# A change to a kernel

A Trainium2 kernel in Tile. Each change is traced through the code before it is run; then its result is given, and at the end why.

## The inputs

From the reference program:

~~~python
D_MODEL = 1024
BATCH = 1
SEQ = 1024
DEPTH = 1
CHUNK = 64
D_MIX = D_MODEL
LRU_WIDTH = D_MIX // 4
LRU_HEADS = 4
LRU_HEAD_DIM = LRU_WIDTH // LRU_HEADS
CONV_WIDTH = 4
LRU_C = 8.0
FOX_WIDTH = D_MIX // 2
FOX_HEAD_DIM = 64
FOX_HEADS = FOX_WIDTH // FOX_HEAD_DIM
Q_BLOCK = 128
RWKV_WIDTH = D_MIX - LRU_WIDTH - FOX_WIDTH
RWKV_HEAD_DIM = 64
RWKV_HEADS = RWKV_WIDTH // RWKV_HEAD_DIM
DECAY_RANK = 32
AAA_RANK = 32
GATE_RANK = 64
N_GROUPS = 4
EXPERTS_PER_GROUP = 4
N_EXPERTS = N_GROUPS * EXPERTS_PER_GROUP
TOP_K = 2
D_EXPERT = 256
NORM_EPS = 1e-6
GN_EPS = 64e-5
LRU_COLS = 2 * LRU_WIDTH
FOX_COLS = 3 * FOX_WIDTH + FOX_HEADS
RWKV_COLS = 3 * RWKV_WIDTH + DECAY_RANK + AAA_RANK + GATE_RANK
D_IN = LRU_COLS + FOX_COLS + RWKV_COLS
kernel_name = 'hybrid_rglru_fox_rwkv7_hiermoe'
~~~

## The kernel

This version passes the check below. Parts that the changes do not touch are left out, as marked.

~~~python
import math
from contextlib import ExitStack
import numpy as np
import concourse.bass as bass
import concourse.tile as tile
from concourse import mybir
from concourse._compat import with_exitstack
F32 = mybir.dt.float32
F16 = mybir.dt.float16
BF16 = mybir.dt.bfloat16
I32 = mybir.dt.int32
AF = mybir.ActivationFunctionType
ALU = mybir.AluOpType
AX = mybir.AxisListType
PSUM = bass.MemoryType.PSUM
DRAM = bass.MemoryType.DRAM
IOA = bass.IndirectOffsetOnAxis
P = 128
S = 1024
D = 1024
NT = S // P
NK = D // P
CH = 64
NCH = S // CH
NE = 16
CAP = 192
EPS = 1e-6
GN_EPS = 64e-5
# ... lines 29 to 34 stand in the diff
_c = 0
for _n, _w in (("mu", 7), ("w0", 2), ("a0", 2), ("kk", 2), ("ka", 2), ("rk", 2), ("lng", 2), ("lnb", 2),
               ("cw", 8), ("cb", 2), ("ba", 2), ("bx", 2), ("lam", 2), ("lg", 2), ("fg", 4), ("g1", 8)):
    PV[_n] = _c
    _c += _w
NPV = _c
BR = {}
_c = 0
for _n, _w in (("g2", 1024), ("fb", 8), ("qn", 64), ("kn", 64), ("gb", 4), ("eb", 16)):
# ... lines 44 to 48 left out
for _n, _w in (("id", 128), ("m0", 192), ("m1", 192), ("tri", 128), ("ones", 128), ("stri", 128), ("tin", 512),
               ("hb", 128), ("b2", 2), ("si", 64), ("iota", 256), ("mq", 128), ("mk", 128), ("tokid", 8),
# ... lines 51 to 55 left out
def hybrid_layer(ctx: ExitStack, tc: tile.TileContext, d, out, dbg=None, stop=99):
    nc = tc.nc
    V, A, G, PE = nc.vector, nc.scalar, nc.gpsimd, nc.tensor
    cnt = [0]
    def T(pool, shape, dt, tag, bufs=None):
        cnt[0] += 1
        kw = {} if bufs is None else {"bufs": bufs}
        return pool.tile(shape, dt, tag=tag, name=f"{tag}_{cnt[0]}", **kw)
    def pool(name, side=None, bufs=1, **kw):
        return tc.tile_pool(name=name, bufs=bufs, side=side, reuse_waits="tile", **kw)
    def dump(name, ap):
        if dbg is not None and name in dbg:
            nc.sync.dma_start(dbg[name], ap)
# ... lines 69 to 79 left out
    py = ctx.enter_context(pool("py"))
    psA = opnp("psA", "right")
    psH = opnp("psH")
    pd = ctx.enter_context(tc.tile_pool(name="pd", bufs=1, space=DRAM))
    def PA():
        return T(psA, [P, 1024], F32, "pa", bufs=2)
# ... lines 86 to 90 left out
    pw = opn("pw")
    pa4 = opn("pa4")
    hT = [T(ph, [P, 2, NK, 512], F16, f"h{k}") for k in range(2)]
    px = opn("px", "right")
    def wload(src):
        st = T(pw, [P, NK, P], F32, "wst", bufs=3)
        nc.sync.dma_start(st, src)
        return st
# ... lines 99 to 108 left out
    def C(n):
        return cf[:, CF[n][0]:CF[n][1]]
    def vec(n, i=0):
        return pv[:, PV[n] + i:PV[n] + i + 1]
    ident = C("id")
# ... lines 114 to 117 left out
    lrw = T(pc, [P, 256], F32, "lrw")
    nc.sync.dma_start(lrw, d["lrw"])
# ... lines 120 to 124 left out
    V.tensor_copy(id16, ident)
    mqb = T(pc, [P, P], BF16, "mqb")
    V.tensor_copy(mqb, C("mq"))
    mkb = T(pc, [P, P], BF16, "mkb")
    V.tensor_copy(mkb, C("mk"))
    idb = T(pc, [P, P], BF16, "idb")
    V.tensor_copy(idb, ident)
    smask = T(pc, [P, NCH, CH], F16, "smask")
    G.memset(smask, 1.0)
    G.memset(smask[:, :, 0:1], 0.0)
    epsb = T(pc, [P, 4], F32, "epsb")
    G.memset(epsb[:, 0:1], EPS)
    G.memset(epsb[:, 1:2], EPS * WS * WS)
    G.memset(epsb[:, 2:3], GN_EPS)
    G.memset(epsb[:, 3:4], 0.0)
    A.activation(epsb[:, 3:4], epsb[:, 3:4], AF.Sqrt)
# ... lines 141 to 148 left out
    def split(src, hi, lo, scale=1.0, eng_hi=None):
        A.activation(hi, src, AF.Copy, scale=scale)
        V.scalar_tensor_tensor(lo, src, scale, hi, op0=ALU.mult, op1=ALU.subtract)
    def inv_sqrt(dst, src, scale, bias, tmp):
        A.activation(tmp, src, AF.Sqrt, scale=scale, bias=bias)
        V.reciprocal(dst, tmp)
    def softplus(dst, u, n, pl, pin=False):
        au = T(pl, [P, n], F32, "sp_a")
        V.tensor_scalar(au, u, -1.0, None, op0=ALU.mult)
        V.tensor_tensor(au, au, u, op=ALU.max)
        e = T(pl, [P, n], F32, "sp_e")
        ex_ = A.activation(e, au, AF.Exp, scale=-1.0)
# ... lines 161 to 163 left out
        V.tensor_scalar(den, e, 2.0, None, op0=ALU.add)
        V.reciprocal(den, den)
        z = T(pl, [P, n], F32, "sp_z")
        V.tensor_tensor(z, e, den, op=ALU.mult)
        z2 = T(pl, [P, n], F32, "sp_z2")
        V.tensor_tensor(z2, z, z, op=ALU.mult)
# ... lines 170 to 174 left out
        V.tensor_tensor(acc, acc, z, op=ALU.mult)
        V.tensor_scalar(den, u, 0.0, None, op0=ALU.max)
        V.tensor_tensor(dst, den, acc, op=ALU.add)
    ss = T(px, [P, NT], F32, "ss1")
    rs = T(px, [P, NT], F32, "rs1")
    for q in range(4):
        dgs = []
        for t in (2 * q, 2 * q + 1):
            xn = T(px, [P, D], F32, "xn", bufs=2)
            A.activation(xn, xts[t], AF.Square, accum_out=ss[:, t:t + 1])
            tm = T(px, [P, 1], F32, "rt", bufs=2)
            inv_sqrt(rs[:, t:t + 1], ss[:, t:t + 1], 1.0 / D, epsb[:, 0:1], tm)
            dg = T(px, [P, P], F32, "dg", bufs=4)
            V.tensor_scalar(dg, ident, rs[:, t:t + 1], None, op0=ALU.mult)
            dgs.append(dg)
        for k2 in range(4):
# ... lines 191 to 196 left out
            for j in range(2):
                k = 2 * k2 + j
                tl = slice((q % 2) * 256, (q % 2) * 256 + 256)
                A.activation(hT[q // 2][:, 0, k, tl], ps[:, j * 256:(j + 1) * 256], AF.Copy, scale=vec("g1", k))
                V.scalar_tensor_tensor(hT[q // 2][:, 1, k, tl], ps[:, j * 256:(j + 1) * 256], vec("g1", k),
                                       hT[q // 2][:, 0, k, tl], op0=ALU.mult, op1=ALU.subtract)
    cls("px", "psH")
    psR = opnp("psR")
    cws = T(pa4, [P, 8], F32, "cws")
    V.tensor_scalar(cws, pv[:, PV["cw"]:PV["cw"] + 8], 1.0 / WS, None, op0=ALU.mult)
    lu = T(pa4, [P, 2], F32, "lu")
    V.tensor_scalar(lu, pv[:, PV["lam"]:PV["lam"] + 2], -1.0, None, op0=ALU.mult)
    spl = T(pa4, [P, 2], F32, "spl")
    softplus(spl, lu, 2, pa4, True)
    p8 = T(pa4, [P, 2], F32, "p8")
    V.tensor_scalar(p8, spl, 8.0, None, op0=ALU.mult)
    m8 = T(pa4, [P, 2], F32, "m8")
    V.tensor_scalar(m8, spl, -8.0, None, op0=ALU.mult)
    def inproj_T(i):
        st = wsts.pop(i) if i in wsts else wload(d["wt"][i])
        w = T(pw, [P, 2, NK, P], F16, "w16", bufs=2)
        split(st, w[:, 0], w[:, 1], WS)
        ps = PA()
        for k in range(NK):
            for wi, hi in ((0, 0), (0, 1), (1, 0)):
# ... lines 222 to 227 stand in the diff
        V.scalar_tensor_tensor(dst[:, 1:], ps[:, 0:S - 1], mu2[:, i:i + 1], dst[:, 1:], op0=ALU.mult, op1=ALU.add)
    pr = opn("pr", "right")
    def RA():
        return T(psR, [P, 1024], F32, "ra", bufs=1)
    def RB():
        return T(psR, [P, 512], F32, "rb", bufs=2)
    def Q(shape=None, dt=F32, bufs=NQ):
        return T(pr, shape or [P, S], dt, "q4", bufs=bufs)
    kri = T(pr, [P, NCH, 3, CH], F32, "kri")
    G.tensor_copy(kri[0:64, :, 1, :], ident[0:64, 0:64].unsqueeze(1).to_broadcast([64, NCH, CH]))
# ... lines 238 to 262 stand in the diff
        A.activation(sg, ps, AF.Sigmoid, bias=vec("w0", ct))
        cum = Q()
        V.tensor_tensor_scan(cum, smask.rearrange("p c t -> p (c t)"), sg, 0.0, op0=ALU.mult, op1=ALU.add)
        gin = sg
        A.activation(gin, cum, AF.Exp, scale=-EXPW)
        gl = T(pr, [P, NCH], F32, "gl")
# ... lines 269 to 295 stand in the diff
        V.tensor_tensor(kk, kk, at, op=ALU.mult)
        for i in range(2):
            V.tensor_tensor(bk[i][:, :, 0, :], c3(kk)[:, 8 * i:8 * i + 8], c3(ginv)[:, 8 * i:8 * i + 8], op=ALU.mult)
        A.activation(at, at, AF.Identity, scale=vec("ka", ct), bias=oka[:, ct:ct + 1])
        V.tensor_tensor(kt_, kt_, at, op=ALU.mult)
        for i in range(2):
            V.tensor_tensor(bk[i][:, :, 1, :], c3(kt_)[:, 8 * i:8 * i + 8], c3(ginv)[:, 8 * i:8 * i + 8], op=ALU.mult)
# ... lines 303 to 316 stand in the diff
                ps = RB()
                for i in range(2):
                    c = 2 * c2 + i
                    PE.matmul(ps[:, i * 192:(i + 1) * 192], bk[c // 8][64 * h:64 * h + 64, c % 8].rearrange("p a b -> p (a b)"),
                              kri[64 * h:64 * h + 64, c].rearrange("p a b -> p (a b)"), start=True, stop=True)
# ... lines 322 to 327 stand in the diff
        for c4 in range(NCH // 4):
            ps = RB()
            for i in range(4):
# ... lines 331 to 357 stand in the diff
        for b in range(2):
            for i in range(2):
                nc.sync.dma_start(tts[i][32 * b:32 * b + 32, :, 32 * b:32 * b + 32],
                                  t1[32 * b + 16 * i:32 * b + 16 * i + 16].rearrange("n m q i -> (m q) n i"))
        tq_ = Q([64, 32, 32])
# ... lines 363 to 383 stand in the diff
            p1 = RB()
# ... lines 385 to 393 stand in the diff
                          start=True, stop=True)
            V.tensor_copy(uc[0:64].rearrange("p h v -> p (h v)"), p2[0:64, 0:P])
# ... lines 396 to 401 stand in the diff
            V.scalar_tensor_tensor(z1, p3[:, 0:P], gl[:, c:c + 1], C("hb"), op0=ALU.mult, op1=ALU.mult)
# ... lines 403 to 445 stand in the diff
            sh = 3 - j
            V.scalar_tensor_tensor(xc[:, sh:], ps[:, 0:S - sh], cws[:, 2 * j + ct:2 * j + ct + 1], xc[:, sh:],
                                   op0=ALU.mult, op1=ALU.add)
    def lru_gates(ct):
        xc = xcs[ct]
        ps = PA()
        mm2(ps, wab[:, ct], xc, 0, P)
        r = rs_[ct] = L()
        A.activation(r, ps, AF.Sigmoid, bias=vec("ba", ct))
        ps = PA()
# ... lines 456 to 461 stand in the diff
        tau = xc
        A.activation(tau, r, AF.Tanh, scale=p8[:, ct:ct + 1])
        A.activation(r, r, AF.Exp, scale=m8[:, ct:ct + 1])
        a2 = L()
        A.activation(a2, r, AF.Square)
        V.scalar_tensor_tensor(tau, a2, 1.0, tau, op0=ALU.add, op1=ALU.mult)
        A.activation(tau, tau, AF.Sqrt)
        V.tensor_tensor(gi, gi, tau, op=ALU.mult)
# ... lines 470 to 515 stand in the diff
    crd = T(pd, [16, S], F16, "crd")
    gqk = T(pc, [P, 64], F32, "gqk")
    V.tensor_tensor(gqk, B("qn"), B("kn"), op=ALU.mult)
    V.tensor_scalar(gqk, gqk, 0.125, None, op0=ALU.mult)
    bia = T(pc, [P, NT, 8], F32, "bia")
    def attn_proj(which, hh, mid=None):
        w = T(pw, [P, 2, NK, 256], F16, "w16", bufs=2)
        for i in range(2):
            st = wload(d["wq"][3 * hh + which][:, :, i * P:(i + 1) * P])
# ... lines 525 to 531 stand in the diff
                for k in range(NK):
# ... lines 533 to 538 stand in the diff
                v1 = T(pa4, [P, 16, 129], F16, "a4", bufs=NL)
                G.memset(v1[:, :, 64:65], 1.0)
                A.activation(v1[:, :, 0:64], p3, AF.Copy, scale=1.0 / WS)
                V.scalar_tensor_tensor(v1[:, :, 65:129], p3, 1.0 / WS, v1[:, :, 0:64], op0=ALU.mult, op1=ALU.subtract)
                nc.sync.dma_start(vd[rows, 4 * hh:4 * hh + 4].rearrange("(t p) h c -> p t (h c)", p=P),
                                  v1.rearrange("p (t h) c -> p t (h c)", t=4))
                continue
            sq = L()
            A.activation(sq, ps, AF.Square)
            s3 = sq.rearrange("p (n v) -> p n v", v=64)
            qss = T(pa4, [P, 3, 16], F32, "qss", bufs=2)
            V.tensor_reduce(qss[:, 0], s3, axis=AX.X, op=ALU.add)
            inv_sqrt(qss[:, 2], qss[:, 0], 1.0 / 64, epsb[:, 1:2], qss[:, 1])
            V.tensor_tensor(s3, p3, qss[:, 2].unsqueeze(2).to_broadcast([P, 16, 64]), op=ALU.mult)
            dst = T(pa4, [P, 16, 2, 64], F16, "a4", bufs=NL)
            if which == 0:
                hi, lo = dst[:, :, 0], dst[:, :, 1]
            else:
                hi, lo = dst[:, :, 1], dst[:, :, 0]
                G.tensor_tensor(s3, s3, gqk.unsqueeze(1).to_broadcast([P, 16, 64]), op=ALU.mult)
            A.copy(hi, s3)
            V.tensor_tensor(lo, s3, hi, op=ALU.subtract)
            dd_ = qd if which == 0 else kd
            nc.sync.dma_start(dd_[rows, 4 * hh:4 * hh + 4].rearrange("(t p) h c -> p t (h c)", p=P),
                              dst.rearrange("p (t h) a b -> p t (h a b)", t=4))
    fst = {}
    def forget1():
        wfs = T(pa4, [P, NK, 8], F32, "wfs")
        nc.sync.dma_start(wfs, d["wf"])
        wf16 = T(pa4, [P, 2, NK, 8], F16, "wf16")
        split(wfs, wf16[:, 0], wf16[:, 1], WS)
        pf_ = PA()
        for t in range(NT):
            for k in range(NK):
                for hi, wi in ((0, 0), (0, 1), (1, 0)):
                    PE.matmul(pf_[:, t * 8:t * 8 + 8], hT[t // 4][:, hi, k, (t % 4) * P:(t % 4) * P + P], wf16[:, wi, k],
                              start=(k == 0 and hi == 0 and wi == 0), stop=(k == NK - 1 and hi == 1))
        u = T(pa4, [P, 64], F32, "fu")
        V.scalar_tensor_tensor(u.rearrange("p (t h) -> p t h", h=8), pf_[:, 0:64].rearrange("p (t h) -> p t h", h=8),
                               -1.0 / WS, B("fb").unsqueeze(1).to_broadcast([P, NT, 8]), op0=ALU.mult, op1=ALU.subtract)
# ... lines 579 to 584 stand in the diff
        PE.matmul(ps[:, 0:64], C("ones"), spf, start=True, stop=True)
        PE.matmul(ps[:, 512:576], C("tri"), spf, start=True, stop=True)
        ex = T(pa4, [P, 64], F32, "ex")
        G.memset(ex[:, 0:8], 0.0)
        for t in range(1, NT):
            V.tensor_tensor(ex[:, 8 * t:8 * t + 8], ex[:, 8 * t - 8:8 * t], ps[:, 8 * t - 8:8 * t], op=ALU.add)
        ncq = T(pa4, [P, NT, 8], F32, "ncq")
        V.tensor_tensor(ncq.rearrange("p t h -> p (t h)"), ps[:, 512:576], ex, op=ALU.add)
        V.tensor_scalar(bia, ncq, PSH, None, op0=ALU.add)
        cst = T(pa4, [P, NT, 8, 2], F16, "cst")
# ... lines 595 to 600 stand in the diff
        for t in range(NT):
            PE.transpose(pst[0:16, t * P:(t + 1) * P], cst[:, t].rearrange("p h r -> p (h r)"), id16)
# ... lines 603 to 620 stand in the diff
    cls("pa4", "pw", "ph")
    po = opn("po")
    def FB(tag, dt=F32, bufs=1):
        t = T(psF, [P, 512], F32, tag, bufs=bufs)
        return t if dt == F32 else t.bitcast(dt)
    KPL = (0, 2, 4, 6, 8, 10)
    KHV = (3, 7)
# ... lines 628 to 634 stand in the diff
    vst = [T(pf, [P, 4, 8, 129], F16, f"v{i}") for i in range(2)]
    ops_, mxs, obs, pvs = {}, {}, {}, {}
    def vload(i):
        nc.scalar.dma_start(vst[i].rearrange("p t h c -> p t (h c)"),
                            vd[512 * i:512 * i + 512].rearrange("(t p) h c -> p t (h c)", p=P))
    def fox_pre(h):
        q3, k1, k2, ql, kh = (T(pf, [P, S], F16, n, bufs=b) for n, b in (("q3", 3), ("k1", 3), ("k2", 2), ("ql", 2), ("kh", 3)))
        nc.sync.dma_start(q3, qd[:, h, :], transpose=True)
# ... lines 643 to 653 left out
    def fox_max(h, qt):
        q3, k1 = ops_[h][0:2]
        n = (qt + 1) * P
        for i, s0 in enumerate(range(0, n, 512)):
# ... lines 658 to 662 left out
            V.tensor_reduce(mxs[h][:, i, qt:qt + 1], sp, axis=AX.X, op=ALU.max)
    def fox_shift(h):
# ... lines 665 to 667 left out
        G.memset(mst[:, :, 0:2], 64.0)
        V.tensor_scalar(mst[:, :, 2], mx, -1.0 / 64, None, op0=ALU.mult)
        V.scalar_tensor_tensor(mst[:, :, 3], mx, -1.0 / 64, mst[:, :, 2], op0=ALU.mult, op1=ALU.subtract)
        ps = FB("m", F16, bufs=NM)
        for t in range(NT):
            PE.transpose(ps[64:68, t * P:(t + 1) * P], mst[:, t], id16)
        A.copy(ops_[h][0][64:68, :], ps[64:68, :])
    SEGS = [(0, kt) for kt in range(4)] + [(1, kt) for kt in range(NT)]
    def fox_av(h, seg):
        i, kt = SEGS[seg]
        q3, _, k2, ql, kh = ops_[h]
# ... lines 679 to 688 left out
        A.activation(pfx, sp, AF.Exp, bias=bia[:, kt, h:h + 1])
# ... lines 690 to 694 left out
        elif seg in KHP:
            G.tensor_scalar(pth, pfx, 1.0, 1.0, op0=ALU.mult, op1=ALU.mult)
        else:
            A.activation(pth, sp, AF.Exp, bias=bia[:, kt, h:h + 1])
        (G if seg in KPL else V).tensor_tensor(ptl, pfx, pth, op=ALU.subtract)
    def fox_pv(h, seg):
# ... lines 701 to 707 left out
        for qt in range(s0 // P, s1 // P):
            j = qt % 4
            qs = slice(qt * P - s0, (qt + 1) * P - s0)
# ... lines 711 to 715 left out
        if kt == 4 * i + 3:
            o4 = ob[:, 0:260].rearrange("p (j v) -> p j v", v=65)
            rl = T(pf, [P, 4], F32, "rl", bufs=2)
            V.reciprocal(rl, o4[:, :, 64])
            oh_ = oal[i][:, :, h * 64:(h + 1) * 64]
            V.tensor_tensor(oh_, o4[:, :, 0:64], rl.unsqueeze(2).to_broadcast([P, 4, 64]), op=ALU.mult)
            osq = T(pf, [P, 4, 64], F32, "osq", bufs=2)
            G.tensor_tensor(osq, oh_, oh_, op=ALU.mult)
            V.tensor_reduce(oss[:, 4 * i:4 * i + 4, h], osq, axis=AX.X, op=ALU.add)
    def wload_o(i):
        w = T(po, [P, 2, 2, D], F16, f"wo{i}")
        for j in range(2):
            st = T(po, [P, D], F32, "wos", bufs=2)
            nc.sync.dma_start(st, d["wo"][i][:, j])
            split(st, w[:, 0, j], w[:, 1, j], WS)
# ... lines 731 to 734 left out
    xpd = T(pd, [S, D], F32, "xpd")
    def partial():
        for t in range(NT):
            qs = slice(t * P, (t + 1) * P)
            xp = T(po, [P, D], F32, "xp", bufs=2)
            nc.sync.dma_start(xp, d["x"][qs, :])
            for hf in range(2):
                ps = FB("op", bufs=NOP)
                cs = slice(hf * 512, hf * 512 + 512)
                for k in (0, 1, 6, 7):
                    for yi, wi in ((0, 0), (0, 1), (1, 0)):
                        PE.matmul(ps, yT[k][:, yi, qs], wo[k // 2][:, wi, k % 2, cs],
                                  start=(k == 0 and yi == 0 and wi == 0), stop=(k == 7 and yi == 1))
                        yield
                V.scalar_tensor_tensor(xp[:, cs], ps, 1.0 / WS, xp[:, cs], op0=ALU.mult, op1=ALU.add)
            nc.sync.dma_start(xpd[qs, :], xp)
    with tc.manual_schedule(engines={mybir.EngineType.PE}):
        fill = partial()
# ... lines 753 to 760 left out
        for u in range(len(units) + LAG):
            if u < len(units):
# ... lines 763 to 773 left out
                if u >= FST:
                    for _ in range(FIL[i]):
                        next(fill, None)
            if u >= LAG:
                fox_pv(*units[u - LAG])
        for _ in fill:
            pass
# ... lines 781 to 784 left out
    for tq in range(2):
        ts = slice(4 * tq, 4 * tq + 4)
        V.tensor_reduce(orr[:, 0, ts], oss[:, ts], axis=AX.X, op=ALU.add)
        inv_sqrt(orr[:, 2, ts], orr[:, 0, ts], 1.0 / 512, epsb[:, 0:1], orr[:, 1, ts])
        dgs = []
        for ti in range(4):
            dg = T(pf, [P, P], F32, "odg", bufs=4)
            V.tensor_scalar(dg, ident, orr[:, 2, 4 * tq + ti:4 * tq + ti + 1], None, op0=ALU.mult)
            dgs.append(dg)
        for c in range(4):
# ... lines 795 to 798 left out
            qs = slice(tq * 512, (tq + 1) * 512)
            A.activation(y[:, 0, qs], ps, AF.Copy, scale=vec("fg", c))
            V.scalar_tensor_tensor(y[:, 1, qs], ps, vec("fg", c), y[:, 0, qs], op0=ALU.mult, op1=ALU.subtract)
# ... lines 802 to 810 left out
    def wexp(e):
        r = []
        for i in range(3):
            st = T(pe, [P, 2048], F32, "est", bufs=2)
            src = d["wgu"][e, i].rearrange("p k c -> p (k c)") if i < 2 else d["wdn"][e].rearrange("p k c -> p (k c)")
            nc.sync.dma_start(st, src)
            w = T(pe, [P, 2, 2048], F16, "e16", bufs=NEW)
            split(st, w[:, 0], w[:, 1], WS)
# ... lines 819 to 827 left out
    V.tensor_copy(stri16, C("stri"))
    one16 = T(pt, [P, P], F16, "one16")
    V.tensor_copy(one16, C("ones"))
    zt = T(po, [P, D], F32, "xp", bufs=2)
    G.memset(zt, 0.0)
    nc.sync.dma_start(out[S:S + P, :], zt)
    nc.sync.dma_start(out[S + P:S + CAP, :], zt[0:CAP - P])
    td = T(pd, [S, 2 * D], F16, "td")
    lg = T(pt, [P, NT, 20], F32, "lg")
    s2 = T(pt, [P, 3, NT], F32, "s2")
    for t in range(NT):
        qs = slice(t * P, (t + 1) * P)
        ps = PA()
        order = (2, 3, 4, 5)
        for k in order:
            for yi, wi in ((0, 0), (0, 1), (1, 0)):
                for hf in range(2):
                    PE.matmul(ps[:, hf * 512:(hf + 1) * 512], yT[k][:, yi, qs], wo[k // 2][:, wi, k % 2, hf * 512:(hf + 1) * 512],
# ... lines 846 to 852 left out
        A.activation(tf, x1, AF.Square, accum_out=s2[:, 0, t:t + 1])
        inv_sqrt(s2[:, 2, t:t + 1], s2[:, 0, t:t + 1], 1.0 / D, epsb[:, 0:1], s2[:, 1, t:t + 1])
        V.scalar_tensor_tensor(tf, x1, s2[:, 2, t:t + 1], g2b, op0=ALU.mult, op1=ALU.mult)
        t16 = T(pt, [P, 2, D], F16, "t16", bufs=2)
        A.copy(t16[:, 0], tf)
        V.tensor_tensor(t16[:, 1], tf, t16[:, 0], op=ALU.subtract)
        nc.sync.dma_start(td[qs, :], t16.rearrange("p a b -> p (a b)"))
        tT = T(pt, [P, 2, NK, P], F16, "tT", bufs=2)
        for i in range(2):
# ... lines 862 to 864 left out
            if i == 0:
                A.copy(tT[:, i].rearrange("p k c -> p (k c)"), ps)
            else:
                V.tensor_copy(tT[:, i].rearrange("p k c -> p (k c)"), ps)
        ps = PO("lg")
# ... lines 870 to 875 left out
    dump("lg", lg)
    def bc(ap, n):
        return ap.unsqueeze(2).to_broadcast([P, NT, n])
# ... lines 879 to 881 left out
    d4 = C("d4").unsqueeze(1).to_broadcast([P, NT, 4])
    def first_max(vals):
        m = R(NT)
        V.tensor_reduce(m, vals, axis=AX.X, op=ALU.max)
        eq = R(NT, 4)
        V.tensor_tensor(eq, vals, bc(m, 4), op=ALU.is_equal)
        V.tensor_tensor(eq, eq, d4, op=ALU.mult)
        em = R(NT)
        V.tensor_reduce(em, eq, axis=AX.X, op=ALU.max)
        V.tensor_tensor(eq, eq, bc(em, 4), op=ALU.is_equal)
# ... lines 892 to 895 left out
    V.tensor_tensor(gx, gl_, bc(gm, 4), op=ALU.subtract)
    A.activation(gx, gx, AF.Exp)
    gp = R(NT)
    V.tensor_reduce(gp, gx, axis=AX.X, op=ALU.add)
    es4 = R(NT, 4, 4)
    for g in range(4):
        V.tensor_tensor(es4[:, :, g], lg[:, :, 4 + 4 * g:8 + 4 * g], sel[:, :, g:g + 1].to_broadcast([P, NT, 4]), op=ALU.mult)
    es = R(NT, 4)
    V.tensor_reduce(es, es4.rearrange("p t g e -> p t e g"), axis=AX.X, op=ALU.add)
    m1, o1 = first_max(es)
    e2 = R(NT, 4)
    V.scalar_tensor_tensor(e2, o1, -1e30, es, op0=ALU.mult, op1=ALU.add)
    m2, o2 = first_max(e2)
    dd = R(NT)
    V.tensor_tensor(dd, m2, m1, op=ALU.subtract)
    A.activation(dd, dd, AF.Exp)
    w1 = R(NT)
    V.scalar_tensor_tensor(w1, dd, 1.0, gp, op0=ALU.add, op1=ALU.mult)
    V.reciprocal(w1, w1)
    V.tensor_scalar(w1, w1, 4096.0, None, op0=ALU.mult)
    w2 = R(NT)
    V.tensor_tensor(w2, w1, dd, op=ALU.mult)
    oe = R(NT, 4)
    V.tensor_tensor(oe, o1, o2, op=ALU.add)
    we = R(NT, 4)
    V.tensor_tensor(o1, o1, bc(w1, 4), op=ALU.mult)
    V.tensor_tensor(o2, o2, bc(w2, 4), op=ALU.mult)
    V.tensor_tensor(we, o1, o2, op=ALU.add)
    M = R(NT, NE)
    W = R(NT, NE)
    for g in range(4):
        sg_ = sel[:, :, g:g + 1].to_broadcast([P, NT, 4])
        V.tensor_tensor(M[:, :, 4 * g:4 * g + 4], oe, sg_, op=ALU.mult)
        G.tensor_tensor(W[:, :, 4 * g:4 * g + 4], we, sg_, op=ALU.mult)
# ... lines 930 to 932 left out
    ps = PO("lg")
    PE.matmul(ps[:, 0:P], one16, Mf, start=True, stop=True)
    exc = R(NT + 1, NE)
    G.memset(exc[:, 0], 0.0)
    for t in range(NT):
        V.tensor_tensor(exc[:, t + 1], exc[:, t], ps[:, t * NE:(t + 1) * NE], op=ALU.add)
    ps = PO("lg")
# ... lines 940 to 944 left out
    V.tensor_tensor(posm, pos, M, op=ALU.mult)
# ... lines 946 to 949 left out
    G.tensor_copy(iota16, C("iota"))
    info = T(pk, [P, NT, NE, 5], F16, "info")
    G.tensor_copy(info[:, :, :, 0], C("tokid").unsqueeze(2).to_broadcast([P, NT, NE]))
    G.memset(info[:, :, :, 4], 1.0)
    V.tensor_copy(info[:, :, :, 1], W)
    V.tensor_tensor(W, W, info[:, :, :, 1], op=ALU.subtract)
    V.tensor_copy(info[:, :, :, 2], W)
    V.tensor_tensor(info[:, :, :, 3], W, info[:, :, :, 2], op=ALU.subtract)
    nmx = T(pk, [P, 1], F32, "nmx")
    V.tensor_reduce(nmx, exc[:, NT], axis=AX.X, op=ALU.max)
    rds = T(pk, [P, 8], F32, "rds")
    V.tensor_tensor(rds, nmx.to_broadcast([P, 8]), C("lim"), op=ALU.is_gt)
    nr = T(pk, [P, 1], F32, "nr")
    V.tensor_reduce(nr, rds, axis=AX.X, op=ALU.add)
    nri = T(pk, [P, 1], I32, "nri")
    V.tensor_copy(nri, nr)
    dump("posm", posm)
# ... lines 967 to 973 left out
    def table(e0, n):
        ps = PM("tb")
        for j in range(n):
            e = e0 + j
            oh = T(pm, [P, NT, 256], F16, "oh", bufs=2)
            V.tensor_tensor(oh, pos16[:, :, e:e + 1].to_broadcast([P, NT, 256]),
                            iota16.unsqueeze(1).to_broadcast([P, NT, 256]), op=ALU.is_equal)
# ... lines 981 to 998 left out
        V.tensor_tensor(s3, s3, C("trash").unsqueeze(1).to_broadcast([P, n, 2]), op=ALU.mult)
        V.tensor_tensor(s_, s_, tb[:, :, 0], op=ALU.add)
        V.tensor_scalar(s3[:, :, 1], s3[:, :, 1], 2.0, C("half"), op0=ALU.mult, op1=ALU.add)
        si = T(pm, [P, 8], I32, "si", bufs=2)
        V.tensor_copy(si[:, 0:2 * n], s_)
        return ww, gi, si
    def expert(e, j, tab):
        ww, gi, si = tab
        w = wexp(e)
        g1 = T(pm, [P, 2 * D], F16, "g1", bufs=2)
        G.indirect_dma_start(g1, None, td, IOA(ap=gi[:, 2 * j:2 * j + 1], axis=0), bounds_check=S - 1)
        g2 = T(pm, [64, 2 * D], F16, "g2", bufs=2)
        G.indirect_dma_start(g2, None, td, IOA(ap=gi[0:64, 2 * j + 1:2 * j + 2], axis=0), bounds_check=S - 1)
        tg = T(pm, [P, 2, NK, CAP], F16, "tg", bufs=2)
        for i in range(2):
            for q in range(2):
# ... lines 1015 to 1021 left out
                if q == 0:
                    A.copy(dst, ps[:, 0:4 * CAP])
# ... lines 1024 to 1035 left out
        A.activation(sg, pg[0][:, 0:2 * CAP], AF.Silu, scale=1.0 / WS)
        V.scalar_tensor_tensor(sg, pg[1][:, 0:2 * CAP], 1.0 / WS, sg, op0=ALU.mult, op1=ALU.mult)
        hd = T(pm, [P, 2, 2, CAP], F16, "hd", bufs=2)
        A.copy(hd[:, 0].rearrange("p f c -> p (f c)"), sg)
        V.tensor_tensor(hd[:, 1].rearrange("p f c -> p (f c)"), sg, hd[:, 0].rearrange("p f c -> p (f c)"), op=ALU.subtract)
# ... lines 1041 to 1043 left out
        for f in range(2):
            for hi, wi in ((0, 0), (0, 1), (1, 0)):
                st, sp = (f == 0 and hi == 0 and wi == 0), (f == 1 and hi == 1)
                for hf in range(2):
                    PE.matmul(pa_[:, hf * 512:(hf + 1) * 512], hd[:, hi, f, 0:P], wd[:, wi, f, hf * 512:(hf + 1) * 512],
                              start=st, stop=sp)
        for f in range(2):
            for hi, wi in ((0, 0), (0, 1), (1, 0)):
                st, sp = (f == 0 and hi == 0 and wi == 0), (f == 1 and hi == 1)
                for hf in range(2):
                    PE.matmul(pb_[64 * hf:64 * hf + 64, :], hd[:, hi, f, P:CAP], wd[:, wi, f, hf * 512:(hf + 1) * 512],
                              start=st, stop=sp)
        ya = T(pm, [P, D], F32, "ya", bufs=2)
        A.activation(ya, pa_, AF.Copy, scale=ww[:, 2 * j:2 * j + 1])
        yb = T(pm, [P, 512], F32, "yb", bufs=2)
        V.tensor_scalar(yb, pb_, ww[:, 2 * j + 1:2 * j + 2], None, op0=ALU.mult)
        G.indirect_dma_start(out, IOA(ap=si[:, 2 * j:2 * j + 1], axis=0), ya, None, compute_op=ALU.add,
                             bounds_check=S + CAP - 1)
        G.indirect_dma_start(out2, IOA(ap=si[:, 2 * j + 1:2 * j + 2], axis=0), yb, None, compute_op=ALU.add,
# ... lines 1063 to 1077 left out
def _const():
    i = np.arange(P)
    j = np.arange(CH)
# ... lines 1081 to 1084 left out
    jj = i % CH
    strict = (jj[:, None] < j[None, :]).astype(np.float32)
    incl = (jj[:, None] <= j[None, :]).astype(np.float32)
    one = np.ones((P, CH), np.float32)
    put("m0", np.concatenate([strict, one, incl], 1))
    put("m1", np.concatenate([strict, incl, one], 1))
    put("tri", (i[:, None] <= i[None, :]))
    put("ones", 1.0)
    put("stri", (i[:, None] < i[None, :]))
    tin = np.zeros((P, 16, 32), np.float32)
    for q in range(2):
        for m in range(16):
            tin[64 * q:64 * q + 64, m, 2 * m + q] = 1.0
    put("tin", tin.reshape(P, 512))
    put("hb", (i[:, None] // CH == i[None, :] // CH))
    put("b2", (i[:, None] // CH == np.arange(2)[None, :]))
    put("si", (jj[:, None] == j[None, :]))
# ... lines 1102 to 1106 left out
    put("trash", np.stack([S + i, S + P + i % CH], 1))
    put("half", (i // CH)[:, None])
    put("lim", np.array([CAP * (r + 1) if CAP * (r + 1) < S else 2 * S for r in range(8)])[None, :])
    return c
def _pack(inp):
# ... lines 1112 to 1116 left out
    for ct in range(2):
# ... lines 1118 to 1138 left out
    for n, k in (("w0", "rwkv_w0"), ("a0", "rwkv_a0"), ("kk", "rwkv_kk"), ("ka", "rwkv_ka"), ("rk", "rwkv_rk"),
                 ("lng", "rwkv_ln_g"), ("lnb", "rwkv_ln_b"), ("cw", "conv_w"), ("cb", "conv_b"), ("ba", "lru_ba"),
# ... lines 1141 to 1146 left out
    o["lrw"] = f(np.concatenate([a["rwkv_w2"][0], a["rwkv_a2"][0], a["rwkv_g2"][0]], 0))
# ... lines 1148 to 1163 left out
def kernel(**inputs):
    import concourse.bacc as _bacc
    from concourse.bass_utils import run_bass_kernel_spmd as _run
# ... lines 1167 to 1176 left out
~~~

## The check

Each version is built for the chip and then run in the instruction-level simulator with its race detector on. The run must end, and the outputs must be finite and agree with the reference within bounds. A version can fail by a data race, a semaphore race, a deadlock, NaN or inf, wrong values, a read of memory that it has not written, or a refusal by the build. The simulator fills memory that was never written with NaN and refuses most reads of bytes that still belong to an earlier tile. Tile gives a tile its slot at its first write; tiles of one tag take their slots in the order in which the code first writes them, while other ready work may be reordered; a deadlock over slots is found when the kernel is built.

## Change 1, to the kernel above

~~~diff
--- before.py
+++ after.py
@@ -29,6 +29,9 @@
 EXPW = math.exp(-0.5)
 WS = 256.0
 NQ = 8
+WC = 0.75
+WT = 36.0
+HPO = 3000
 NEW = 7
 PSH = 12.0 * math.log(2.0)
 PV = {}
@@ -222,6 +225,7 @@
                 for hf in range(2):
                     PE.matmul(ps[:, hf * 512:(hf + 1) * 512], w[:, wi, k, :], hT[hf][:, hi, k, :],
                               start=(k == 0 and wi == 0 and hi == 0), stop=(k == NK - 1 and wi == 1))
+                    yield 0.213
         return ps
     def shifted(ps, i, dst):
         A.activation(dst, ps, AF.Copy, scale=omu[:, i:i + 1])
@@ -238,25 +242,41 @@
     G.tensor_copy(kri[64:128, :, 2, :], ident[64:128, 64:128].unsqueeze(1).to_broadcast([64, NCH, CH]))
     zbd = [T(pr, [P, 2, CH], F32, f"zbd{i}") for i in range(2)]
     lr = Q()
-    shifted(inproj_T(0), 0, lr)
-    A.activation(lr[0:32], lr[0:32], AF.Tanh)
-    A.activation(lr[64:128], lr[64:128], AF.Sigmoid)
     def mm2(ps, lhsT, rhs_t, lo, hi):
         for hf in range(2):
             PE.matmul(ps[:, hf * 512:(hf + 1) * 512], lhsT, rhs_t[lo:hi, hf * 512:(hf + 1) * 512], start=True, stop=True)
     def c3(ap):
         return ap.rearrange("p (c t) -> p c t", c=NCH)
-    def rwkv_in(ct):
+    def low_rank():
+        ps = yield from inproj_T(0)
+        shifted(ps, 0, lr)
+        A.activation(lr[0:32], lr[0:32], AF.Tanh)
+        A.activation(lr[64:128], lr[64:128], AF.Sigmoid)
+    def rwkv_in(ct, res):
         kt_ = T(pr, [P, S], F32, "kraw")
-        shifted(inproj_T(1 + 3 * ct), 1 + 3 * ct, kt_)
+        ps = yield from inproj_T(1 + 3 * ct)
+        shifted(ps, 1 + 3 * ct, kt_)
         rt_ = T(pr, [P, S], F32, "rraw")
-        shifted(inproj_T(2 + 3 * ct), 2 + 3 * ct, rt_)
+        ps = yield from inproj_T(2 + 3 * ct)
+        shifted(ps, 2 + 3 * ct, rt_)
         vt_ = T(pr, [P, CH + S], F32, "vt")
         G.memset(vt_[:, 0:CH], 0.0)
-        shifted(inproj_T(3 + 3 * ct), 3 + 3 * ct, vt_[:, CH:])
-        return kt_, rt_, vt_
+        ps = yield from inproj_T(3 + 3 * ct)
+        shifted(ps, 3 + 3 * ct, vt_[:, CH:])
+        res[ct] = kt_, rt_, vt_
     def rwkv(ct, kt_, rt_, vt_):
         cs = slice(ct * P, (ct + 1) * P)
+        kk = Q()
+        A.activation(kk, kt_, AF.Copy, scale=vec("kk", ct))
+        sq = Q()
+        A.activation(sq, kk, AF.Square)
+        ps = RA()
+        mm2(ps, C("hb"), sq, 0, P)
+        rnb = sq
+        V.tensor_scalar(rnb, ps, 1e-24, None, op0=ALU.max)
+        A.activation(rnb, rnb, AF.Sqrt)
+        V.reciprocal(rnb, rnb)
+        yield 1.8
         ps = RA()
         mm2(ps, lrw[0:32, cs], lr, 0, 32)
         sg = Q()
@@ -269,27 +289,12 @@
         G.tensor_copy(gl, c3(gin)[:, :, CH - 1])
         ginv = cum
         A.activation(ginv, cum, AF.Exp, scale=EXPW)
+        yield 1.6
         ps = RA()
         mm2(ps, lrw[32:64, cs], lr, 32, 64)
         at = Q()
         A.activation(at, ps, AF.Sigmoid, bias=vec("a0", ct))
-        kk = Q()
-        A.activation(kk, kt_, AF.Copy, scale=vec("kk", ct))
-        sq = Q()
-        A.activation(sq, kk, AF.Square)
-        pn = RB()
-        for t in range(NT):
-            PE.matmul(pn[:, 2 * t:2 * t + 2], sq[:, t * P:(t + 1) * P], C("b2"), start=True, stop=True)
-        rn = T(pr, [P, 16], F32, "rn")
-        A.activation(rn, pn[:, 0:16], AF.Sqrt)
-        V.tensor_scalar(rn, rn, 1e-12, None, op0=ALU.max)
-        V.reciprocal(rn, rn)
-        rnb = sq
-        G.tensor_copy(rnb.rearrange("p (a b) -> p a b", b=64), rn.unsqueeze(2).to_broadcast([P, 16, 64]))
-        ps = RA()
-        for t in range(NT):
-            PE.matmul(ps[:, t * P:(t + 1) * P], rnb[:, t * P:(t + 1) * P], ident, start=True, stop=True)
-        V.tensor_tensor(kk, kk, ps, op=ALU.mult)
+        V.tensor_tensor(kk, kk, rnb, op=ALU.mult)
         bk = [Q([P, 8, 2, CH]) for _ in range(2)]
         V.tensor_tensor(kri[:, :, 0, 1:], c3(kk)[:, :, 1:], c3(gin)[:, :, 0:CH - 1], op=ALU.mult)
         G.tensor_copy(kri[:, :, 0, 0:1], c3(kk)[:, :, 0:1])
@@ -303,14 +308,7 @@
         V.tensor_tensor(kri[0:64, :, 2, :], c3(rt_[0:64]), c3(gin[0:64]), op=ALU.mult)
         V.tensor_tensor(kri[64:128, :, 1, :], c3(rt_[64:128]), c3(gin[64:128]), op=ALU.mult)
         V.scalar_tensor_tensor(rt_, rt_, vec("rk", ct), kt_, op0=ALU.mult, op1=ALU.mult)
-        ps = RA()
-        for hf in range(2):
-            PE.matmul(ps[:, hf * 512:(hf + 1) * 512], C("hb"), rt_[:, hf * 512:(hf + 1) * 512], start=True, stop=True)
-        bv = Q()
-        V.tensor_tensor(bv, vt_[:, CH:], ps, op=ALU.mult)
-        if ct == 0:
-            dump("gin0", gin)
-            dump("bv0", bv)
+        yield 13.5
         ma = T(pr, [P, NCH, 2, 3, CH], F32, "ma")
         for c2 in range(NCH // 2):
             for h in range(2):
@@ -322,6 +320,29 @@
                 V.tensor_tensor(ma[:, 2 * c2:2 * c2 + 2, h].rearrange("p c a b -> p c (a b)"),
                                 ps[:, 0:384].rearrange("p (c n) -> p c n", c=2),
                                 C(f"m{h}").unsqueeze(1).to_broadcast([P, 2, 192]), op=ALU.mult)
+                yield 0.2
+        mch = ma.rearrange("p c h s t -> p (c h) s t")
+        ai = Q([P, 32, 32])
+        for b in range(2):
+            V.transpose(ai[32 * b:32 * b + 32], mch[32 * b:32 * b + 32, :, 0, 32 * b:32 * b + 32].rearrange("p n t -> p t n"))
+        A.copy(ai[64:128], ai[0:64])
+        tmp_ = Q([P, 2, 16, 32])
+        tm, tp = tmp_[:, 0], tmp_[:, 1]
+        G.tensor_copy(tm.rearrange("p m i -> p (m i)"), C("tin"))
+        for j in range(31):
+            mj = j // 2 + 1
+            n = 31 - j
+            V.tensor_tensor(tp[:, 0:mj, 0:n], ai[:, j + 1:32, j].unsqueeze(1).to_broadcast([P, mj, n]),
+                            tm[:, 0:mj, j:j + 1].to_broadcast([P, mj, n]), op=ALU.mult)
+            V.tensor_tensor(tm[:, 0:mj, j + 1:32], tm[:, 0:mj, j + 1:32], tp[:, 0:mj, 0:n], op=ALU.subtract)
+        t1 = T(pd, [64, 16, 2, 32], F32, "t1", bufs=2)
+        for q in range(2):
+            nc.sync.dma_start(t1[:, :, q, :], tm[64 * q:64 * q + 64])
+        yield 0.3
+        ps = RA()
+        mm2(ps, C("hb"), rt_, 0, P)
+        bv = Q()
+        V.tensor_tensor(bv, vt_[:, CH:], ps, op=ALU.mult)
         uv = [Q([P, 8, 2, CH]) for _ in range(2)]
         for i in range(2):
             G.memset(uv[i][0:64], 0.0)
@@ -331,27 +352,7 @@
                 c = 4 * c4 + i
                 PE.transpose(ps[:, i * P:(i + 1) * P], vt_[:, c * CH:c * CH + P], ident)
             A.copy(uv[c4 // 2][64:128, 4 * (c4 % 2):4 * (c4 % 2) + 4].rearrange("p c h v -> p (c h v)"), ps[64:128, :])
-        if ct == 0:
-            pass
-        a1 = T(pd, [2, 32, 32, 32], F32, "a1", bufs=2)
-        mch = ma.rearrange("p c h s t -> p (c h) s t")
-        for b in range(2):
-            nc.sync.dma_start(a1[b].rearrange("n j t -> j n t"), mch[32 * b:32 * b + 32, :, 0, 32 * b:32 * b + 32])
-        ai = Q([P, 32, 32])
-        for q in range(2):
-            nc.sync.dma_start(ai[64 * q:64 * q + 64].rearrange("p j t -> p (j t)"), a1.rearrange("b n j t -> (b n) (j t)"))
-        tmp_ = Q([P, 2, 16, 32])
-        tm, tp = tmp_[:, 0], tmp_[:, 1]
-        G.tensor_copy(tm.rearrange("p m i -> p (m i)"), C("tin"))
-        for j in range(31):
-            mj = j // 2 + 1
-            n = 31 - j
-            V.tensor_tensor(tp[:, 0:mj, 0:n], ai[:, j:j + 1, j + 1:32].to_broadcast([P, mj, n]),
-                            tm[:, 0:mj, j:j + 1].to_broadcast([P, mj, n]), op=ALU.mult)
-            V.tensor_tensor(tm[:, 0:mj, j + 1:32], tm[:, 0:mj, j + 1:32], tp[:, 0:mj, 0:n], op=ALU.subtract)
-        t1 = T(pd, [64, 16, 2, 32], F32, "t1", bufs=2)
-        for q in range(2):
-            nc.sync.dma_start(t1[:, :, q, :], tm[64 * q:64 * q + 64])
+            yield 0.5
         tts = [Q([64, 16, 64]) for _ in range(2)]
         for x_ in tts:
             G.memset(x_, 0.0)
@@ -363,21 +364,44 @@
         t11, qt = tq_[0:32], tq_
         for i in range(2):
             V.transpose(t11[:, 16 * i:16 * i + 16], tts[i][0:32, :, 0:32])
+        yield WT
         ps = RA()
         for n in range(32):
             PE.matmul(ps[32:64, n * 32:(n + 1) * 32], mch[0:32, n, 0, 32:64], t11[:, n, :], start=True, stop=True)
         A.copy(qt[32:64].rearrange("p n i -> p (n i)"), ps[32:64, :])
+        yield 1.5
         ps = RA()
         for n in range(32):
             PE.matmul(ps[0:32, n * 32:(n + 1) * 32], qt[32:64, n, :], tts[n // 16][32:64, n % 16, 32:64], start=True, stop=True)
         for i in range(2):
             A.activation(tts[i][0:32, :, 32:64], ps[0:32, 512 * i:512 * i + 512].rearrange("p (n i) -> p n i", n=16), AF.Copy, scale=-1.0)
-        if ct == 0:
-            dump("ma0", ma)
-            dump("kri0", kri)
         og = Q([P, NCH, CH])
+        on = uv
         for z in zbd:
             G.memset(z, 0.0)
+        yps = RA()
+        st = T(pr, [P, 3, NCH], F32, "gnst")
+        osq = T(pr, [P, 4, CH], F32, "osq", bufs=1)
+        def norm4(g):
+            g4 = slice(4 * g, 4 * g + 4)
+            V.tensor_reduce(st[:, 0, g4], og[:, g4], axis=AX.X, op=ALU.add)
+            A.activation(st[:, 1, g4], st[:, 0, g4], AF.Copy, scale=-1.0 / CH)
+            V.tensor_tensor(og[:, g4], og[:, g4], st[:, 1, g4].unsqueeze(2).to_broadcast([P, 4, CH]), op=ALU.add)
+            A.activation(osq, og[:, g4], AF.Square)
+            V.tensor_reduce(st[:, 0, g4], osq, axis=AX.X, op=ALU.add)
+            inv_sqrt(st[:, 2, g4], st[:, 0, g4], 1.0 / CH, epsb[:, 2:3], st[:, 1, g4])
+            o8 = slice(4 * (g % 2), 4 * (g % 2) + 4)
+            G.memset(on[g // 2][0:64, o8, 0], 0.0)
+            G.memset(on[g // 2][64:128, o8, 1], 0.0)
+            for h in range(2):
+                os_ = slice(64 - 64 * h, 128 - 64 * h)
+                V.tensor_tensor(on[g // 2][os_, o8, h, :], og[os_, g4], st[os_, 2, g4].unsqueeze(2).to_broadcast([64, 4, CH]),
+                                op=ALU.mult)
+        def out4(g):
+            for c in range(4 * g, 4 * g + 4):
+                PE.matmul(yps[:, c * CH:(c + 1) * CH], on[c // 8][:, c % 8].rearrange("p h v -> p (h v)"), C("si"),
+                          start=True, stop=True)
+        yield 1.5
         for c in range(NCH):
             z0, z1 = (z.rearrange("p h v -> p (h v)") for z in (zbd[c % 2], zbd[(c + 1) % 2]))
             mc, uc = ma[:, c], uv[c // 8][:, c % 8]
@@ -385,9 +409,12 @@
             for h in range(2):
                 PE.matmul(p1[0:64, h * CH:(h + 1) * CH], mc[:, h, 0, :], uc[:, h, :], start=(h == 0), stop=False,
                           skip_group_check=True)
+            if c:
+                yield WC
             PE.matmul(p1[0:64, 0:P], kri[:, c, 0, :], z0, start=False, stop=True, skip_group_check=True)
             npv = T(pr, [64, P], F32, "npv", bufs=2)
             V.tensor_scalar(npv, p1[0:64, 0:P], -1.0, None, op0=ALU.mult)
+            yield WC
             p2 = RB()
             for h in range(2):
                 PE.matmul(p2[0:64, h * CH:(h + 1) * CH], tts[c // 8][:, 2 * (c % 8) + h, :], npv[:, h * CH:(h + 1) * CH],
@@ -396,6 +423,7 @@
             p3 = RB()
             PE.matmul(p3[:, 0:P], kri[:, c, 1:3, :].rearrange("p a b -> p (a b)"), z0, start=True, stop=False,
                       skip_group_check=True)
+            yield WC
             for h in range(2):
                 PE.matmul(p3[:, h * CH:(h + 1) * CH], mc[:, h, 1:3, :].rearrange("p a b -> p (a b)"), uc[:, h, :],
                           start=False, stop=(h == 1), skip_group_check=True)
@@ -403,43 +431,31 @@
             for h in range(2):
                 os_ = slice(64 - 64 * h, 128 - 64 * h)
                 A.copy(og[os_, c, :], p3[os_, h * CH:(h + 1) * CH])
-        st = T(pr, [P, 3, NCH], F32, "gnst")
-        V.tensor_reduce(st[:, 0], og, axis=AX.X, op=ALU.add)
-        A.activation(st[:, 1], st[:, 0], AF.Copy, scale=-1.0 / CH)
-        V.tensor_tensor(og, og, st[:, 1].unsqueeze(2).to_broadcast([P, NCH, CH]), op=ALU.add)
-        sq = Q([P, NCH, CH])
-        A.activation(sq, og, AF.Square)
-        V.tensor_reduce(st[:, 0], sq, axis=AX.X, op=ALU.add)
-        inv_sqrt(st[:, 2], st[:, 0], 1.0 / CH, epsb[:, 2:3], st[:, 1])
-        on = [Q([P, 8, 2, CH]) for _ in range(2)]
+            if c % 4 == 3:
+                norm4(c // 4)
+            if c % 4 == 2 and c > 4:
+                out4(c // 4 - 1)
+        gps = [RB(), RB()]
+        yield 6.0
+        out4(3)
+        yr = Q()
         for i in range(2):
-            G.memset(on[i][0:64, :, 0], 0.0)
-            G.memset(on[i][64:128, :, 1], 0.0)
-            for h in range(2):
-                os_ = slice(64 - 64 * h, 128 - 64 * h)
-                cs8 = slice(8 * i, 8 * i + 8)
-                V.tensor_tensor(on[i][os_, :, h, :], og[os_, cs8], st[os_, 2, cs8].unsqueeze(2).to_broadcast([64, 8, CH]),
-                                op=ALU.mult)
-        ps = RA()
-        for c in range(NCH):
-            PE.matmul(ps[:, c * CH:(c + 1) * CH], on[c // 8][:, c % 8].rearrange("p h v -> p (h v)"), C("si"), start=True, stop=True)
-        yr = Q()
-        A.activation(yr, ps, AF.Identity, scale=vec("lng", ct), bias=vec("lnb", ct))
+            hs_ = slice(512 * i, 512 * i + 512)
+            A.activation(yr[:, hs_], yps[:, hs_], AF.Identity, scale=vec("lng", ct), bias=vec("lnb", ct))
         V.tensor_tensor(yr, yr, bv, op=ALU.add)
-        ps = RA()
-        mm2(ps, lrw[64:128, cs], lr, 64, 128)
-        V.tensor_tensor(yr, yr, ps, op=ALU.mult)
-        dump(f"yc{ct}", yr)
         y = T(py, [P, 2, S], F16, f"y{6 + ct}")
+        for i in range(2):
+            hs_ = slice(512 * i, 512 * i + 512)
+            PE.matmul(gps[i], lrw[64:128, cs], lr[64:128, hs_], start=True, stop=True)
+            V.tensor_tensor(yr[:, hs_], yr[:, hs_], gps[i], op=ALU.mult)
         yT[6 + ct] = y
         split(yr, y[:, 0], y[:, 1])
-    rwkv(0, *rwkv_in(0))
     NL = 6
     def L():
         return T(pa4, [P, S], F32, "a4", bufs=NL)
     xcs, gis, rs_, ges, hss = {}, {}, {}, {}, {}
     def lru_x(ct):
-        ps = inproj_T(7 + ct)
+        ps = yield from inproj_T(7 + ct)
         xc = xcs[ct] = L()
         A.activation(xc, ps, AF.Identity, scale=cws[:, 6 + ct:7 + ct], bias=vec("cb", ct))
         for j in range(3):
@@ -456,6 +472,7 @@
         mm2(ps, wxb[:, ct], xc, 0, P)
         gi = gis[ct] = L()
         A.activation(gi, ps, AF.Sigmoid, bias=vec("bx", ct))
+        yield 3.4
     def lru_scan(ct):
         xc, r, gi = xcs[ct], rs_[ct], gis[ct]
         V.tensor_tensor(gi, gi, xc, op=ALU.mult)
@@ -470,46 +487,31 @@
         hss[ct] = a2
         V.tensor_tensor_scan(a2, r, gi, 0.0, op0=ALU.mult, op1=ALU.add)
     def lru_out(ct):
-        ps = inproj_T(9 + ct)
+        ps = yield from inproj_T(9 + ct)
         r = rs_[ct]
         A.activation(r, ps, AF.Gelu_apprx_tanh, scale=1.0 / WS)
         V.tensor_tensor(hss[ct], hss[ct], r, op=ALU.mult)
-    lrs = T(pa4, [P, NT], F32, "lrs")
-    ltm = T(pa4, [P, NT], F32, "ltm")
-    def lru_n1():
-        pn = PA()
+    def lru_norm():
         sqs = []
         for ct in range(2):
             sq = L()
             A.activation(sq, hss[ct], AF.Square)
             sqs.append(sq)
-        for t in range(NT):
+        ps = PA()
+        for hf in range(2):
+            hs_ = slice(512 * hf, 512 * hf + 512)
             for ct in range(2):
-                PE.matmul(pn[:, t:t + 1], sqs[ct][:, t * P:(t + 1) * P], C("ones")[:, 0:1], start=(ct == 0), stop=(ct == 1))
-        inv_sqrt(lrs, pn[:, 0:NT], 1.0 / 256, epsb[:, 0:1], ltm)
+                PE.matmul(ps[:, hs_], C("ones"), sqs[ct][:, hs_], start=(ct == 0), stop=(ct == 1))
         rb = sqs[0]
-        G.tensor_copy(rb.rearrange("p (t c) -> p t c", t=NT), lrs.unsqueeze(2).to_broadcast([P, NT, P]))
-        return rb
-    def lru_n2(rb):
-        ps = PA()
-        for t in range(NT):
-            PE.matmul(ps[:, t * P:(t + 1) * P], rb[:, t * P:(t + 1) * P], ident, start=True, stop=True)
+        A.activation(rb, ps, AF.Sqrt, scale=1.0 / 256, bias=epsb[:, 0:1])
+        V.reciprocal(rb, rb)
         for ct in range(2):
-            V.tensor_tensor(hss[ct], hss[ct], ps, op=ALU.mult)
+            V.tensor_tensor(hss[ct], hss[ct], rb, op=ALU.mult)
             y = T(py, [P, 2, S], F16, f"y{ct}")
             yT[ct] = y
             A.activation(y[:, 0], hss[ct], AF.Copy, scale=vec("lg", ct))
             V.scalar_tensor_tensor(y[:, 1], hss[ct], vec("lg", ct), y[:, 0], op0=ALU.mult, op1=ALU.subtract)
-    lru_x(0)
-    lru_x(1)
-    lru_gates(0)
-    lru_scan(0)
-    lru_gates(1)
-    lru_scan(1)
-    lru_out(0)
-    lru_out(1)
-    in1 = rwkv_in(1)
-    rwkv(1, *in1)
+        yield 3.4
     qd = T(pd, [S, 8, P], F16, "qd")
     kd = T(pd, [S, 8, P], F16, "kd")
     vd = T(pd, [S, 8, 129], F16, "vd")
@@ -525,7 +527,7 @@
             split(st, w[:, 0, :, i * P:(i + 1) * P], w[:, 1, :, i * P:(i + 1) * P], WS)
         for tq in range(2):
             if tq and mid is not None:
-                mid()
+                yield from mid()
             ps = PA()
             for ti in range(4):
                 t = 4 * tq + ti
@@ -533,6 +535,7 @@
                     for hi, wi in ((0, 0), (0, 1), (1, 0)):
                         PE.matmul(ps[:, ti * 256:(ti + 1) * 256], hT[t // 4][:, hi, k, (t % 4) * P:(t % 4) * P + P],
                                   w[:, wi, k], start=(k == 0 and hi == 0 and wi == 0), stop=(k == NK - 1 and hi == 1))
+                        yield 0.107
             rows = slice(512 * tq, 512 * tq + 512)
             p3 = ps.rearrange("p (n v) -> p n v", v=64)
             if which == 2:
@@ -579,6 +582,7 @@
         spf = T(pa4, [P, 64], F32, "spf")
         softplus(spf, u, 64, pa4)
         fst["spf"] = spf
+        yield 4.0
     def forget2():
         spf = fst["spf"]
         ps = PA()
@@ -595,6 +599,7 @@
         V.tensor_scalar(cst[:, :, :, 0], ncq, 1.0 / 64, None, op0=ALU.mult)
         V.scalar_tensor_tensor(cst[:, :, :, 1], ncq, 1.0 / 64, cst[:, :, :, 0], op0=ALU.mult, op1=ALU.subtract)
         fst["cst"] = cst
+        yield 0.2
     def forget3():
         cst = fst["cst"]
         pst = PA().bitcast(F16)[:, 0:S]
@@ -603,18 +608,45 @@
         crow = T(pa4, [16, S], F16, "crow")
         V.tensor_copy(crow, pst[0:16, :])
         nc.sync.dma_start(crd, crow)
-    rb_ = {}
-    def m1():
-        rb_[0] = lru_n1()
-    def m2():
-        lru_n2(rb_[0])
-    attn_proj(0, 0, m1)
-    attn_proj(1, 0, m2)
-    forget1()
-    attn_proj(2, 0, forget2)
-    attn_proj(0, 1, forget3)
-    attn_proj(1, 1)
-    attn_proj(2, 1)
+        yield 0.5
+    ins = {}
+    def dense():
+        yield from low_rank()
+        yield from rwkv_in(0, ins)
+        yield from lru_x(0)
+        yield from lru_x(1)
+        yield from lru_gates(0)
+        lru_scan(0)
+        yield from lru_out(0)
+        yield from lru_gates(1)
+        lru_scan(1)
+        yield from lru_out(1)
+        yield from rwkv_in(1, ins)
+        yield from attn_proj(0, 0, lru_norm)
+        yield from attn_proj(1, 0, forget1)
+        yield from attn_proj(2, 0, forget2)
+        yield from attn_proj(0, 1, forget3)
+        yield from attn_proj(1, 1)
+        yield from attn_proj(2, 1)
+    with tc.manual_schedule(engines={mybir.EngineType.PE}):
+        dn = dense()
+        def fill(t):
+            while t > 0:
+                c = next(dn, None)
+                if c is None:
+                    return
+                t -= c
+        for ct in range(2):
+            while ct not in ins:
+                fill(0.1)
+            rw = rwkv(ct, *ins[ct])
+            while True:
+                with tc.high_priority(offset=HPO):
+                    w = next(rw, None)
+                if w is None:
+                    break
+                fill(w)
+        fill(1e9)
     cls("psA", "psR", "pr")
     pf = opn("pf", "right")
     psF = opnp("psF")
@@ -628,7 +660,7 @@
     KHP = ()
     MAXO = (0, 1, 2, 3, 4, 5, 6, 7)
     SHI = 10
-    LAG, FST = 2, 16
+    LAG, FST = 3, 16
     FIL = (2, 2, 3, 3, 2, 2, 2, 2, 2, 2, 3, 3)
     NSB, NM, NO, NOP = 3, 2, 1, 2
     oal = [T(pf, [P, 4, 512], F32, f"oal{i}") for i in range(2)]
~~~

### Trace

1. Hunks in order.
   - Constants `WC`, `WT`, `HPO` are added.
   - `inproj_T` becomes a generator (tag "pa"). `low_rank`, `rwkv_in`, `rwkv`, the lru helpers except `lru_scan`, and the attention helpers become generators too.
   - The kk norm is moved up and rewritten on RA; tag "rn" is dropped.
   - `bv` moves below the triangular solve.
   - `ai` comes from `V.transpose`, replacing DRAM tile `a1`.
   - `on = uv`, `yps = RA()`, `norm4`/`out4` and tag "osq" enter the chunk loop. The gate product moves to two RB tiles.
   - `lru_norm` replaces `lru_n1`/`lru_n2`.
   - A driver interleaves both streams under `manual_schedule` for PE, with `high_priority` on the rwkv side.
   - `LAG` goes from 2 to 3.

2. kk norm. `mm2(ps, C("hb"), sq, 0, P)`: "hb" is 128x128, one where i//64 matches, so each row gets its head's sum of squares. Then max 1e-24, Sqrt, reciprocal equals the old 1/max(sqrt, 1e-12). `rnb = sq` is rewritten after PE reads it, a tracked WAR. `V.tensor_tensor(kk, kk, rnb)` has both inputs in SBUF at partition 0. The numbers match.

3. `ai`. The old layout was ai[(b n), j, t] = mch[32b+j, n, 0, 32b+t]. The new input view is [p, t, n]. The kept line `V.transpose(t11[...], tts[i][0:32, :, 0:32])` works block by block, giving out[i, n, p] = in[p, n, i]. Hence new ai[32b+n, t, j] = mch[32b+j, n, 0, 32b+t]. The consumer reads `ai[:, j+1:32, j].unsqueeze(1)`. j=0: t 1..31, n=31, mj=1. j=15: t 16..31, n=16, mj=8. j=30: t=31, n=1, mj=16. Same elements as the old `ai[:, j:j+1, j+1:32]`. Input and output start at 32b. Rows 64..127 come from `A.copy(ai[64:128], ai[0:64])`, as the old q loop gave. The Trainium skill describes the DVE transpose as independent 32x32 blocks, which is what is asked here.

4. Is `ma` complete when read? The c2 loop writes all 16 chunks and both h before the transpose. The DRAM round trip's waits leave with `a1`, and the new reads are tracked tile reads.

5. Tag "q4", NQ=8. lr stays live throughout.
   - Before bk: lr, kk, sg, cum, at, since rnb has been consumed; with bk this is 7.
   - Then bk dies after `ma`; ai and tmp_ come in.
   - bv and two uv give lr, ai, tmp_, bv, uv, uv = 6; two tts make 8. tq_ needs ai or tmp_ freed. ai ends with the DVE loop and tmp_ with the DMA to t1, neither needing a later PE instruction.
   - og: lr, bv, 2 uv, 2 tts, og, with tq_ finished: at most 8.
   - yr: lr, bv, 2 on, og, yr; the `on` pair no longer takes new slots.

6. Does `on = uv` overwrite values still needed? norm4(0) runs after c=3 and writes `on[0][:, 0:4]`. Chunk 4 reads uv[0][:, 4], and no chunk reads earlier uc. norm4(1) writes 4:8 after c=7; norm4(3) writes on[1] 4:8 after c=15. The p3 matmuls reading uc were issued earlier, so the WAR is tracked. Coverage: zeros in [0:64, h0] and [64:128, h1], data in [64:128, h0] and [0:64, h1]. All quarters are written.

7. `out4`: c=6 gives g=0, c=10 gives 1, c=14 gives 2, and the tail gives 3. Each follows its norm4. yps first writes at c=6. Does RA with one buffer block? Between c=6 and the yr reads no other RA is taken; `p1/p2/p3` and gps are RB. The prior RA is evacuated by `A.activation(tts[i][0:32, :, 32:64], ...)` before the loop. rwkv(1)'s first RA comes after yps is read by ACT. Every column range has start=True and stop=True, so cleared bits in the bank destroy nothing that accumulates.

8. norm4 per group: mean over 64, subtract, square into osq, reduce, inv_sqrt at `st[:, 2, g4]`. og for c=4g..4g+3 is fully written by the two `A.copy` calls. It is the same arithmetic as before on 4-chunk slices.

9. RB in the chunk loop, two buffers. p1(c) is freed by npv, p2(c) by the copy into uc, p3(c) by z1 and the og copies. p1(c+1)'s first matmuls need one slot; p2(c) has gone. Dense matmuls placed at the yields use only "pa". p1's start clears bits in its own bank, and PA occupies other banks (2x2 banks for pa, 2 for ra, 2 for rb: 8). So open accumulations survive the interleave.

10. Gate: gps[i] is [128, 512], lhsT lrw[64:128, cs], rhs lr[64:128, 512 cols], both at partition 64. yr*gps has one PSUM input.

11. PE order is now fixed, so could a dense PE instruction wait for an rwkv instruction further down? The only shared slots are kraw, rraw and vt, one buffer each. Before rwkv_in(1), dense needs 10.2 (x0) + 10.2 (x1) + 3.4 + 10.2 (out0) + 3.4 + 10.2 = 47.7. rwkv(0) spends 1.8+1.6+13.5, then 16 fills of one matmul (3.4), 0.4, and four of about 0.64 (2.6): about 23.3 before `yield WT`. The last readers of kt_ (bk), rt_ (hb mm2) and vt_ (transposes) are all emitted before WT. So rwkv_in(1) begins inside the 36 of WT, and its writes wait only on earlier PE work. No cycle.

12. Does rwkv need anything dense emits later? `while ct not in ins: fill(0.1)` guarantees the inputs. lr is written by low_rank, first in dense. Helper names (L, NL, qd, fst, crd) are all bound before `dn` is first advanced.

13. Weight order: 0,1,2,3,7,8,9,10,4,5,6 before and after, so `wsts` pops agree. Tag "a4", 6 buffers: scan(1) holds xc1, hss0, r1, gi1, a2 = 5. In lru_norm: hss0, hss1, sq, dst and two sqs = 6, and sq and dst end without later PE work.

14. `lru_norm`: the "ones" matmul sums 128 rows, two ct accumulate per bank with start at ct=0, giving a 256-wide sum. Sqrt with scale 1/256 and eps, then reciprocal. Equal to the old route.

15. bv: rt_ holds r*rk*k until mm2, and vt_ is unmodified. Correct despite the move.

16. Space: osq adds 1024 B, less 64 B each for rn, lrs and ltm (before padding). The total cannot be formed from the printed lines.

17. `LAG = 3`: fox_pv(u-3) follows fox_av(u) on PE. Buffer counts of pth/ptl are left out. Even with two, pth(u) would wait on pv(u-2), issued after scores u+1; those need a score slot, and NSB=3 leaves one, as scores u-1 drain once pv(u-3) is done. No cycle is visible.

18. Weighing: no value fault and no slot cycle was found. Residual risks are the extra 1 KiB, `high_priority` inside manual scheduling, and the strided transpose operand. The riskiest new access is norm4 overwriting uv while the scan continues, closed by `o8` covering only chunks whose p3 is already issued. The forecast is a pass.

Verdict before the run: it passes the check (chance of passing: 80 in 100).

### Result

The version passed the check.

## Why change 1 passed

A near version deadlocked:

~~~text
DeadlockException: Deadlock detected!
Tile q4_180_1288 (needed by I-1341, InstTensorCopy from kernel.py::434) is waiting for a slot of tag 'q4' of pool 'pr' (bufs=8); all of that tag's slots are held by q4_152_959, q4_153_961, q4_154_962, q4_159_1001, q4_160_1002, q4_181_1289, q4_182_1290, q4_84_396.
Tile w16_259_1878 (needed by I-1881, InstActivation from kernel.py::153) is waiting for a slot of tag 'w16' of pool 'pw' (bufs=2); all of that tag's slots are held by w16_192_1333, w16_210_1464.
Tile rb_198_1372 (needed by I-1373, InstMatmult from kernel.py::411) is waiting for a slot of tag 'rb' of pool 'psR' (bufs=2); all of that tag's slots are held by rb_189_1322, rb_197_1361.
[cut]
~~~

From that version to this one:

~~~diff
--- before.py
+++ after.py
@@ -377,8 +377,5 @@
             A.activation(tts[i][0:32, :, 32:64], ps[0:32, 512 * i:512 * i + 512].rearrange("p (n i) -> p n i", n=16), AF.Copy, scale=-1.0)
         og = Q([P, NCH, CH])
-        on = [Q([P, 8, 2, CH]) for _ in range(2)]
-        for i in range(2):
-            G.memset(on[i][0:64, :, 0], 0.0)
-            G.memset(on[i][64:128, :, 1], 0.0)
+        on = uv
         for z in zbd:
             G.memset(z, 0.0)
@@ -395,4 +392,6 @@
             inv_sqrt(st[:, 2, g4], st[:, 0, g4], 1.0 / CH, epsb[:, 2:3], st[:, 1, g4])
             o8 = slice(4 * (g % 2), 4 * (g % 2) + 4)
+            G.memset(on[g // 2][0:64, o8, 0], 0.0)
+            G.memset(on[g // 2][64:128, o8, 1], 0.0)
             for h in range(2):
                 os_ = slice(64 - 64 * h, 128 - 64 * h)
~~~

The q4 tag is where this version could most easily break: `NQ = 8`, and `lr` is held to the end. Through the chunk loop `lr`, `bv`, two `uv`, two `tts` and `og` are live, which is 7. The line `on = uv` keeps it there, since the normalised output takes no new slot. Reuse is sound in value: `norm4` runs at `c % 4 == 3`, writes only `o8` of that group, and every matmul reading those `uc` chunks is already emitted. The two memsets inside `norm4` clear the halves that still hold `uv` data.

The near version allocated two further `on` tiles and cleared them before the loop, so 9 were needed. The message shows it: q4_180, needed by an InstTensorCopy, waits for a slot; that instruction is likely `A.copy(og[os_, c, :], ...)`. The eight holders, read by creation order, are likely `lr` (84), `bv` (152), `uv` (153, 154), `tts` (159, 160) and `on` (181, 182). `uv`, `tts` and `on` are needed by later chunks, and those need `og`. The rb line is likely a consequence: the copies from p3 into `og` cannot run, so its slot is kept. The w16 wait likely follows too, as dense matmuls sit behind the stuck ones in fixed PE order. The deciding rule is Tile's slot grant at first write, and the message bears it out.

The trace in hindsight. The forecast was right. Steps 5 and 6 decided it: the slot count and the safe overwrite of `uv`. Step 5's "at most 8" is loose; with `tq_` gone the loop holds 7. Step 11 is false in "16 fills of one matmul (3.4)": one fill draws the 3.4 yield of `lru_gates`, so they total 15 × 0.213 + 3.4, about 6.6, and dense stands near 27.0 at `yield WT`, not 23.3. It also names `bk` as the last reader of `kt_`; the last is `V.scalar_tensor_tensor(rt_, rt_, vec("rk", ct), kt_, ...)`, which is likewise emitted before WT. Its conclusion survives, since 27.0 < 47.7 < 63. Step 16 is false in "64 B each for rn, lrs and ltm": `lrs` and `ltm` are 32 B each. Step 17 rested on left-out lines and an assumed buffer count. The result settles the doubts on space, priority within manual scheduling and the transpose operand for the checker only; the chip is not run.

To carry over. When work is moved inside a loop whose tiles share one tag, count every tile live across the loop against `bufs`, including one first written in the loop after others took slots before it. If a buffer is reused in place, check that each overwritten slice has had its last read emitted.
